# Two-layer modulated network: attention with gated convolution, Hyena mixing and MLPs

A Trainium2 kernel in raw Bass, and a series of changes to it. Each change is traced through the code, then its result is given.

The sync engine streams each weight unit into `w_raw` in four groups, scalar copies them into `w_hi`, and vector and gpsimd form the remainders in `w_lo`, so the tensor engine multiplies split operands into the four `acc` banks. A startup phase runs four `startup` calls, which build windowed filters in `win` and `filt`, transform them into the `aux` banks, copy them to `kout` and store them to `k_dram`. Norms feed `modulate`, a pipeline in which vector writes four slots of `summed`, scalar makes the high half of the activation and vector the low half. Each engine runs its own program, and named semaphores such as `filt_made`, `kf_full`, `k_stored`, `xn_ready`, `nrm_hi`, `normed` and `mv_ready` order the work between them.

## The inputs

The reference program's inputs, by name, type and shape:

~~~text
x: float32 [1, 256, 2048]
c: float32 [1, 2048]
ctx: float32 [1, 256, 2048]
c_ctx: float32 [2048]
mod_w: float32 [2, 2048, 12288]
mod_b: float32 [2, 12288]
norm_mix_g: float32 [2, 2048]
norm_ffn_g: float32 [2, 2048]
ffn_w1: float32 [2, 2048, 8192]
ffn_w2: float32 [2, 8192, 2048]
ev_w_in: float32 [1, 2048, 4608]
ev_q_norm: float32 [1, 128]
ev_k_norm: float32 [1, 128]
ev_conv_w: float32 [1, 3, 1024]
ev_w_out: float32 [1, 2048, 2048]
od_w_in: float32 [1, 2048, 6144]
od_conv_w: float32 [1, 3, 6144]
od_conv_b: float32 [1, 6144]
od_f_w1: float32 [1, 33, 64]
od_f_b1: float32 [1, 64]
od_f_freq: float32 [1, 64]
od_f_w2: float32 [1, 64, 64]
od_f_b2: float32 [1, 64]
od_f_w3: float32 [1, 64, 4096]
od_f_decay: float32 [1, 4096]
od_skip: float32 [1, 2048]
od_w_out: float32 [1, 2048, 2048]
final_g: float32 [2048]
~~~

## The kernel

This version passes the check below. Parts that the changes do not touch are left out, as marked.

~~~python
import math
from contextlib import ExitStack
import concourse.bass as bass
import numpy as np
from concourse import mybir
ALU = mybir.AluOpType
ACT = mybir.ActivationFunctionType
AX = mybir.AxisListType
F32 = mybir.dt.float32
F32R = mybir.dt.float32r
ds = bass.ds
P = 128
D_MODEL = 2048
T = 256
NCH = D_MODEL // P
HEAD_DIM = 128
N_Q = 8
N_KV = 2
ATTN_W = N_Q * HEAD_DIM
KV_W = N_KV * HEAD_DIM
CONV_W = D_MODEL - ATTN_W
KV_HI = ATTN_W + 2 * KV_W
D_FF = 4 * D_MODEL
GRID_W = 64
BANDS = 16
FEMB = 1 + 2 * BANDS
FHID = 64
EPS = 1e-6
SCALE = HEAD_DIM ** -0.5
NF = 2 * T
TWO_PI = 2 * math.pi
U_KV = 0
U_Q = 1
U_CONV = 3
U_EVOUT = 9
U_F0 = 13
U_D = 45
U_ODOUT = 57
U_F1 = 61
U_END = 93
START = 8
MU_F0 = 12
MU_D = 32
MU_F1 = 36
def share(n, units, mods):
    return [(c // 8, c % 8) for c in range(n * mods * 8 // units, (n + 1) * mods * 8 // units)]
def chunks_of(tiles):
    return [(m, 2 * i + c) for m, i in tiles for c in range(2)]
def ends(tiles):
    return next((m for m, i in tiles if i == 7), None)
VEC = {}
NVEC = 0
# ... lines 53 to 57 left out
TAB = {}
NTAB = 0
# ... lines 60 to 62 left out
SCR = 7168
NORM_STEPS = (17, 34, 51, 119, 136, 204)
ROT_INDEX = {0: 0, 2: 1, 3: 2, 4: 3, 5: 4}
TWO_PI_PARTS = (6.28125, 0.0019350051879882812, 3.0199159795074593e-07)
ROUND = 1.5 * 2.0 ** 23
PI_IN = 3.1415925
class Steps:
    def __init__(self, eng, sem):
        self.eng, self.sem, self.base, self.n = eng, sem, 0, 0
    def done(self, ins):
        ins.then_inc(self.sem, 1)
        self.n += 1
        return self.base + self.n
    def wait(self, mark):
        self.eng.wait_ge(self.sem, mark)
    def last(self):
        return self.base + self.n
    def loop(self, count, per, start=0):
        return _StepsLoop(self, count, per, start)
class _StepsLoop:
    def __init__(self, steps, count, per, start):
        self.s, self.count, self.per, self.start = steps, count, per, start
    def __enter__(self):
        s = self.s
        self.base0 = s.base + s.n
        self.cm = s.eng.Fori(self.start, self.start + self.count)
        i = self.cm.__enter__()
        s.base, s.n = (i - self.start) * self.per + self.base0 if self.start else i * self.per + self.base0, 0
        return i
    def __exit__(self, *e):
        s = self.s
        if e[0] is None:
            assert s.n == self.per, (s.n, self.per)
        r = self.cm.__exit__(*e)
        s.base, s.n = self.base0 + self.count * self.per, 0
        return r
def kernel_body(nc, x_in, ctx_in, vec_in, tab_in, rope_in, inv_in, small_in, fw3_in, decay_in,
                    mod_w, ffn_w1, ffn_w2, ev_w_in, ev_w_out, od_w_in, od_w_out, out):
    stack = ExitStack()
    with stack:
        def sb(name, shape, dt=F32):
            return stack.enter_context(nc.sbuf_tensor(name, shape, dt))
        def sem(name):
            return stack.enter_context(nc.semaphore(name))
# ... lines 107 to 128 left out
        acc = [stack.enter_context(nc.psum_tensor(f"acc{i}", [P, 512], F32)) for i in range(4)]
        aux = [stack.enter_context(nc.psum_tensor(f"aux{i}", [P, 512], F32)) for i in range(4)]
        k_dram = nc.dram_tensor("k_freq", [4, P, 4, 512], F32, kind="Internal").ap()
        def v_(name, a=0, n=None):
            o, m = VEC[name]
            return vec[:, o + a:o + a + (m if n is None else n)]
# ... lines 135 to 137 left out
        inv = late[:, :].rearrange("p (r t) -> p r t", r=4)
        rope = late
        fh = late[0:FHID + 1, 0:2 * T].rearrange("p (i t) -> p i t", i=2)
        feats = late[0:FEMB, 2 * T:3 * T + FHID]
        fw2 = late[0:FHID, 3 * T + FHID:3 * T + 2 * FHID]
        ctx_raw = scr[:, 0:4096].rearrange("p (k t) -> p k t", k=NCH)
        f_sum = scr[:, 4096:5120].rearrange("p (t c) -> p t c", t=2)
        f_dif = scr[:, 5120:6144].rearrange("p (t c) -> p t c", t=2)
        rows = scr[0:2, 6144:7168].rearrange("p (i n) -> p i n", i=2)
        mlp_t = scr[0:FHID, 6144:7168].rearrange("p (i t) -> p i t", i=4)
        win = worked[:, :, :].rearrange("p (i f) t -> p i (f t)", i=2)
        filt = summed[:, :, :].rearrange("p f t -> p (f t)")[:, 0:1024].rearrange("p (i c) -> p i c", i=2)
        kout = [m_acc, m_out]
        qT = scr[:, 0:2048].rearrange("p (h t) -> p h t", h=N_Q)
        kT = scr[:, 2048:3072].rearrange("p (g s) -> p g s", g=N_KV)
        vtok = scr[:, 3072:4096].rearrange("p (g k d) -> p g k d", g=N_KV, k=4)
        prob = scr[:, 4096:5120].rearrange("p (i s) -> p i s", i=2)
        probT = scr[:, 5120:7168].rearrange("p (i k t) -> p i k t", i=2, k=4)
        vT = scr[:, 5120:6144].rearrange("p (g s) -> p g s", g=N_KV)
        hsq = scr[:, 4096:5120].rearrange("p (i s) -> p i s", i=2)
        diag = scr[:, 6144:7168].rearrange("p (i s) -> p i s", i=2)
        c_blk = scr[:, 4096:5120].rearrange("p (f t) -> p f t", f=4)
        y_blk = scr[:, 5120:6144].rearrange("p (f t) -> p f t", f=4)
        def pair(n):
            return kT[:, :, n * T:n * T + T] if n < 2 else qT[:, 2 * n - 4:2 * n - 2, :]
# ... lines 163 to 169 left out
        def center_of(slot):
            return summed[:, slot, 1:T + 1]
        def V(name):
            return slice(VEC[name][0], VEC[name][0] + 1)
        def x_items(shift):
            return [(x, rstd, gm, lambda k: mv[:, shift + k:shift + k + 1], act_a, k) for k in range(NCH)]
        ctx_items = [i for k in range(NCH) for i in
# ... lines 177 to 219 left out
        b_val = sem("b_val")
        b_hi = sem("b_hi")
        b_made = sem("b_made")
        z_full = sem("z_full")
        arg_ready = sem("arg_ready")
        sin_done = sem("sin_done")
        abs_done = sem("abs_done")
        h_full = sem("h_full")
        win_ready = sem("win_ready")
        filt_made = sem("filt_made")
        kf_full = sem("kf_full")
        kout_ready = sem("kout_ready")
        k_stored = [sem(f"k_stored{i}") for i in range(2)]
        hsq_ready = sem("hsq_ready")
        hsum_full = sem("hsum_full")
        hvar_ready = sem("hvar_ready")
        hroot_ready = sem("hroot_ready")
        hdiag_ready = sem("hdiag_ready")
        hbc_full = sem("hbc_full")
        hn_ready = sem("hn_ready")
        rot_full = sem("rot_full")
        head_ready = sem("head_ready")
        vt_full = sem("vt_full")
        vt_ready = sem("vt_ready")
        s_full = sem("s_full")
# ... lines 245 to 261 left out
        def _(sp):
            sp.dma_start(vec[:, :], vec_in).then_inc(consts_in, 16)
            sp.dma_start(tab[:, :], tab_in).then_inc(consts_in, 16)
            sp.dma_start(late[0:FHID + 1, :], small_in).then_inc(small_landed, 16)
            def raw_free(u, kg):
                if kg == 3:
                    sp.wait_ge(row_full, u)
                else:
                    sp.wait_ge(raw_used, u * 3 + (kg - 2))
            def mod_tiles(tiles):
                for (mu, mrow, mcol, m_first), i in tiles:
                    if not (m_first and i < 2):
                        sp.wait_ge(m_steps, mu * 16 + (2 * i - 2))
                    sp.dma_start(m_raw[:, i % 2, :].rearrange("p (c n) -> p c n", c=2),
                                 mod_w[ds(mrow + 256 * i, 256), ds(mcol, 512)]
                                 .rearrange("(c p) n -> p c n", p=P)).then_inc(m_landed[i % 2], 16)
            def unit(u, w, row, col, own=(), before=(), first=False):
                for kg in range(4):
                    if first:
                        raw_free(START, kg)
                    else:
                        sp.wait_ge((lo_even, lo_odd)[kg % 2], (u - 1) * 2 + (kg // 2 + 1))
                    sp.dma_start(w_raw[:, kg, :].rearrange("p (c n) -> p c n", c=4),
                                 w[ds(row + kg * 512, 512), ds(col, 512)].rearrange("(c p) n -> p c n", p=P))\
                        .then_inc(landed[kg], 16)
                    mod_tiles(before[2 * kg + 2:2 * kg + 4] if kg < 3 else own[0:2])
            def mod0(mu, first=False):
                return [((mu, 0, mu * 512 + 8 * 512, first), i) for i in range(8)]
            def mod1(mu):
                return [((mu, D_MODEL, mu * 512 - 16 * 512, False), i) for i in range(8)]
            def mods(mu, tiles):
                return [(mod0 if isinstance(mu, int) and mu + m < 16 else mod1)(mu + m)[i] for m, i in tiles]
            def mod_block(u, first=False):
                for kg in range(4):
                    if not first:
                        raw_free(u, kg)
                    sp.dma_start(w_raw[:, kg, :].rearrange("p (c n) -> p c n", c=4),
                                 mod_w[kg * 512:kg * 512 + 512, ds(u * 512, 512)]
                                 .rearrange("(c p) n -> p c n", p=P)).then_inc(landed[kg], 16)
            mod_block(0, True)
            sp.dma_start(x[:, :, :], x_in).then_inc(x_landed, 16)
            mod_block(1)
            sp.dma_start(ctx_raw, ctx_in).then_inc(ctx_landed, 16)
            with sp.Fori(2, START) as i:
                mod_block(i)
            sp.wait_ge(h_full, 8)
            unit(U_KV, ev_w_in, 0, ATTN_W, mod0(0, True), first=True)
            unit(U_Q, ev_w_in, 0, 0, mod0(1), mod0(0))
# ... lines 310 to 325 left out
            def mlp1(q, u, mod=None):
                unit(u, ffn_w1, D_MODEL, q * 2048, mod(0) if mod else ())
                with sp.Fori(1, 4) as m:
                    unit(u + m, ffn_w1, D_MODEL, q * 2048 + m * 512, mod(m) if mod else (), mod(m - 1) if mod else ())
                unit(u + 4, ffn_w2, q * 2048 + D_FF, 0, (), mod(3) if mod else ())
                with sp.Fori(1, 4) as m:
                    unit(u + m + 4, ffn_w2, q * 2048 + D_FF, m * 512)
# ... lines 333 to 335 left out
            def hyena(j, before):
                for n, col in enumerate((1, 2, 0)):
                    unit(j * 3 + (U_D - 3 + n), od_w_in, 0, j * 512 + (col * D_MODEL - 512),
                         mods(j + (MU_D - 1), share(n, 3, 1)),
                         mods(j + (MU_D - 1), share(n - 1, 3, 1)) if n else before)
# ... lines 341 to 349 left out
            for n in range(4):
                sp.wait_ge(out_ready, 4 * n + 4)
                sp.dma_start(out[:, 4 * n:4 * n + 4, :], scr[:, 1024 * n:1024 * n + 1024]
                             .rearrange("p (k t) -> p k t", k=4)).then_inc(out_stored, 16)
            sp.wait_ge(out_stored, 64)
        @block.gpsimd
        def _(pool):
            def lo(u, kg, first=False):
# ... lines 358 to 362 left out
                pool.tensor_tensor(w_lo[:, 1, :], w_raw[:, kg, :], w_hi[:, 1, :].bitcast(F32),
                                   ALU.subtract).then_inc(lo_odd, 1)
            lo(0, 1, True)
            with pool.Fori(0, U_END - 1) as u:
# ... lines 367 to 370 left out
        def _(pe):
            def gemm(u, rhs, ready=None, with_ctx=False, mid=None, first=False, n=T):
                for kg in range(4):
                    pe.wait_ge(hi_done, u * 4 + (kg + 1))
                    if ready is not None:
                        s, base, per = ready
                        pe.wait_ge(s, base + per * 4 * (kg + 1))
                    for part, w_part, parts in (("hi", w_hi, (0, n)), ("lo", w_lo, (0,))):
                        if part == "lo":
# ... lines 380 to 401 left out
            def mod_sum(mu):
                pe.wait_ge(m_steps, mu * 16 + 16)
                for ft in range(4):
                    mm = pe.matmul(aux[3][:, ft:ft + 1], m_out[:, ft * P:ft * P + P], ones[:, 0:1],
                                   start=True, stop=True)
                mm.then_inc(m_sum, 1)
# ... lines 408 to 436 left out
            def spectrum(j):
                pe.wait_ge(filt_made, j * 2 + 2)
                for r in range(4):
                    for tt in range(2):
                        mm = pe.matmul(aux[r][:, :], fwd[:, tt, r * P:r * P + P],
                                       (f_sum if r < 2 else f_dif)[:, tt, :], start=(tt == 0), stop=(tt == 1))
                    mm.then_inc(kf_full, 1)
# ... lines 444 to 461 left out
            def startup(j, first=False, rows_made=False):
                for tt in range(2):
                    if not rows_made:
                        mod_rows(j * 2 + tt, tt, first)
                    filters(j, tt, first)
                    mod_turn(j * 2 + tt, tt, first)
                spectrum(j)
# ... lines 469 to 484 left out
            with pe.Fori(0, 2) as m:
                gemm(m + U_Q, act_a)
                pe.wait_ge(mv_ready, m + 1)
                mod_sum(m + 1)
            pe.wait_ge(mv_ready, 3)
            for g in range(N_KV):
                for kc in range(4):
# ... lines 492 to 518 left out
            def scores(i):
                h, qt = divmod(i, 2)
                if i >= 2:
                    pe.wait_ge(exp_done, i - 1)
                pe.matmul(aux[i % 2][:, :], qT[:, h, qt * P:qt * P + P], kT[:, h // 4, :],
                          start=True, stop=True).then_inc(s_full, 1)
            def turn(i):
                pe.wait_ge(p_ready, i + 1)
                if i >= 2:
                    pe.wait_ge(pt_copied, i - 1)
                for kc in range(4):
                    mm = pe.transpose(acc[i % 2][:, kc * P:kc * P + P], prob[:, i % 2, kc * P:kc * P + P], ident)
                mm.then_inc(pt_full, 1)
# ... lines 532 to 552 left out
            with pe.Fori(0, 2) as j:
                for n in range(3):
                    gemm(j * 3 + (U_CONV + n), act_a)
                    pe.wait_ge(mv_ready, j * 3 + (3 + n))
                    mod_sum(j * 3 + (3 + n))
            with pe.Fori(0, 3) as m:
                gemm(m + U_EVOUT, act_b, (b_made, 0, 1))
                pe.wait_ge(mv_ready, m + 9)
                mod_sum(m + 9)
            gemm(U_EVOUT + 3, act_b)
            norm(2)
            with pe.Fori(0, 4) as q:
                for n in range(8):
# ... lines 566 to 568 left out
                    if end is not None:
                        pe.wait_ge(mv_ready, q * 5 + (MU_F0 + end))
                        mod_sum(q * 5 + (MU_F0 + end))
            norm(3)
            def inverse(j):
                pe.wait_ge(yf_ready, j * 2 + 2)
                for ct in range(4):
                    for r in range(4):
                        mm = pe.matmul(aux[ct // 2][:, ct % 2 * T:ct % 2 * T + T], yf[:, r, ct * P:ct * P + P],
                                       inv[:, r, :], start=(r == 0), stop=(r == 3))
                    mm.then_inc(y_full, 1)
            def turn(j):
                pe.wait_ge(u_ready, j * 4 + 4)
                pe.wait_ge(b_made, j * 4 + 80)
                for tt in range(2):
                    for ft in range(4):
                        mm = pe.transpose(aux[tt][:, ft * P:ft * P + P], u_blk[:, ft, tt * P:tt * P + P], ident)
                    mm.then_inc(ut_full, 1)
            def hyena(j, first=False):
                for n in range(3):
                    gemm(j * 3 + (U_D + n), act_a, (normed, 48, 1),
                         mid=(None if first else (lambda: inverse(j - 1)), None, lambda: turn(j))[n])
                pe.wait_ge(ut_ready, j * 2 + 2)
                pe.wait_ge(mv_ready, j + MU_D)
                mod_sum(j + MU_D)
                pe.wait_ge(mv_ready, j + (MU_D + 1))
                for r in range(4):
                    for tt in range(2):
                        mm = pe.matmul(aux[r][:, :], fwd[:, tt, r * P:r * P + P], uT[:, tt, :],
                                       start=(tt == 0), stop=(tt == 1))
                    mm.then_inc(u_full, 1)
            pe.wait_ge(inv_landed, 16)
            hyena(0, True)
            with pe.Fori(1, 4) as j:
                hyena(j)
            gemm(U_ODOUT, act_b, (b_made, 80, 1), mid=lambda: inverse(3))
            with pe.Fori(1, 4) as m:
                gemm(m + U_ODOUT, act_b)
            norm(4)
            def mlp1(q, mods):
                with pe.Fori(0, 4) as m:
                    gemm(q * 8 + m + U_F1, act_a, (normed, 64, 1))
                    if mods:
                        pe.wait_ge(mv_ready, m + MU_F1)
                        mod_sum(m + MU_F1)
                with pe.Fori(0, 4) as m:
# ... lines 615 to 620 left out
        def _(dve):
            own = Steps(dve, dve_s)
            TT, TS, STT = dve.tensor_tensor, dve.tensor_scalar, dve.scalar_tensor_tensor
            def lo(u, kg, first=False):
                dve.wait_ge(hi_done, u * 4 + (kg + 1))
                if not first:
                    dve.wait_ge(ws_free, u * 3 + kg // 2)
                TT(w_lo[:, 0, :], w_raw[:, kg, :], w_hi[:, 0, :].bitcast(F32), ALU.subtract).then_inc(lo_even, 1)
            def mod_chunks(chunks, first):
                for mu, k in chunks:
# ... lines 631 to 644 left out
            def body(u, evac, mod=None, chunks=None, mod_first=False, mid=None, last=False):
                if chunks is None:
                    chunks = [(mod, k) for k in range(16)] if mod is not None else []
                quarter = len(chunks) // 4
                mod_chunks(chunks[:quarter], mod_first)
                lo(u, 2)
                if mid:
                    mid()
                rest = 12 if len(chunks) == 16 else len(chunks)
                mod_chunks(chunks[quarter:rest], mod_first)
                if not last:
                    lo(u + 1, 0)
                mod_chunks(chunks[rest:], mod_first)
                evac()
                if mod is not None:
                    dve.wait_ge(m_sum, mod + 1)
                    TT(mv[:, ds(mod * 4 + 32, 4)], aux[3][:, 0:4], vec[:, ds(mod * 4 + (VEC["mod_b"][0] + 32), 4)],
                       ALU.add).then_inc(mv_ready, 1)
            def fetch(u, ft, dst):
                dve.wait_ge(psum_full, u * 4 + (ft + 1))
                dve.tensor_copy(dst, acc[ft][:, 0:T]).then_inc(psum_free, 1)
            def center(ft):
                return summed[:, ft, 1:T + 1]
            def low(dst, b):
                for ft in range(4):
                    dve.wait_ge(b_hi, b + (ft + 1))
                    c = dst(ft)
                    TT(act_b[:, c, T:2 * T], worked[:, ft, :], act_b[:, c, 0:T].bitcast(F32), ALU.subtract)\
                        .then_inc(b_made, 1)
# ... lines 674 to 681 left out
            def clear_squares(n17):
                dve.wait_ge(sq_steps, n17) if not (isinstance(n17, int) and n17 == 0) else None
                dve.memset(sq_sum[:, :], 0.0).then_inc(sq_steps, 1)
            def add_squares(step, sq, slots):
                for i, slot in enumerate(slots):
                    dve.wait_ge(sq_act, sq + (i + 1))
                    dve.wait_ge(sq_steps, step + i)
                    TT(sq_sum[:, :], sq_sum[:, :], worked[:, slot, :], ALU.add).then_inc(sq_steps, 1)
            def residual(u, m, gate, xu, step):
                for ft in range(4):
                    dve.wait_ge(psum_full, u * 4 + (ft + 1))
                    xc = x[:, ds(m * 4 + ft, 1), :].rearrange("p o t -> p (o t)")
                    STT(out=xc, in0=acc[ft][:, 0:T], scalar=mv[:, ds(m * 4 + (gate + ft), 1)], in1=xc,
                        op0=ALU.mult, op1=ALU.add).then_inc(psum_free, 1)
                add_squares(step, xu * 4 + 32, range(4))
            def root(width, src, n, full, var, rootr, div):
                dve.wait_ge(full, n)
                s = [stat[:, i, 0:width] for i in range(6)]
                TS(s[0], src, 1.0 / div, EPS, ALU.mult, ALU.add).then_inc(var, 1)
                dve.wait_ge(rootr, n if var is var_ready else 1)
                own.wait(own.done(dve.reciprocal(s[2], s[1])))
                own.wait(own.done(TT(s[3], s[2], s[2], ALU.mult)))
                own.wait(own.done(TT(s[4], s[3], s[0], ALU.mult)))
                own.wait(own.done(TS(s[5], s[4], -0.5, 1.5, ALU.mult, ALU.add)))
                own.wait(own.done(TT(s[3], s[2], s[5], ALU.mult)))
            def norm(n):
                root(2, aux[0][:, 0:2], n + 1, ms_full, var_ready, root_ready, D_MODEL)
                for tt in range(2):
                    ins = TS(sq_sum[:, tt * P:tt * P + P], ident, stat[:, 3, tt:tt + 1], None, ALU.mult)
                ins.then_inc(diag_ready, 1)
            def modulate(base, items, n_rstd):
                dve.wait_ge(rstd_ready, n_rstd)
                for i in range(len(items) + 2):
                    if i < len(items):
                        src, r, _, _, dst, k = items[i]
                        TT(center(i % 4), src[:, k, :], r[:, :], ALU.mult).then_inc(xn_ready, 1)
                    if i >= 2:
                        _, _, _, _, dst, k = items[i - 2]
                        dve.wait_ge(nrm_hi, base + i - 1)
                        TT(dst[:, k, T:2 * T], worked[:, (i - 2) % 4, :], dst[:, k, 0:T].bitcast(F32), ALU.subtract)\
                            .then_inc(normed, 1)
            def gain(dst, scale, g):
                own.wait(own.done(STT(out=dst[:, :], in0=scale, scalar=1.0, in1=g, op0=ALU.add, op1=ALU.mult)))
            dve.wait_ge(expc, 1)
            own.wait(own.done(TS(silu[:, 2, :], silu[:, 1, :], 1.0, None, ALU.add)))
            own.wait(own.done(dve.reciprocal(silu[:, 1, :], silu[:, 2, :])))
            TT(silu[:, 0, :], vec[:, 0:32], silu[:, 1, :], ALU.mult).then_inc(silu_ready, 1)
            dve.wait_ge(silu_ready, 1)
            for layer in range(2):
                dve.wait_ge(z_full, layer + 1)
                z, k1, k2 = mlp_t[:, 0, :], mlp_t[:, 1, :], mlp_t[:, 3, :]
                own.wait(own.done(TS(z, aux[2 + layer][0:FHID, 0:T], vec[0:FHID, V("f_b%d" % (layer + 1))],
                                     vec[0:FHID, V("f_freq")], ALU.add, ALU.mult)))
                own.wait(own.done(TS(k1, z, 1 / TWO_PI, ROUND, ALU.mult, ALU.add)))
                own.wait(own.done(TS(k2, k1, ROUND, None, ALU.subtract)))
                for part in TWO_PI_PARTS:
                    own.wait(own.done(STT(out=z, in0=k2, scalar=-part, in1=z, op0=ALU.mult, op1=ALU.add)))
                TS(k1, z, -PI_IN, PI_IN, ALU.max, ALU.min).then_inc(arg_ready, 1)
            def first_modulation(u, tt):
                dve.wait_ge(row_turned, u + 1)
                dve.tensor_copy(mc[:, :, ds(u * 4, 4)], acc[2 + tt][:, 0:8].rearrange("p (f s) -> p s f", s=2))\
                    .then_inc(mc_ready, 1)
            def windowed(j, tt):
                dve.wait_ge(win_ready, j * 2 + (tt + 1))
                for i in range(2):
                    mark = own.done(STT(out=filt[:, i, :], in0=win[:, i, :], scalar=0.05, in1=aux[i][:, :],
                                        op0=ALU.add, op1=ALU.mult))
                own.wait(mark)
                own.done(TT(f_sum[:, tt, :], filt[:, 0, :], filt[:, 1, :], ALU.add))
                TT(f_dif[:, tt, :], filt[:, 0, :], filt[:, 1, :], ALU.subtract).then_inc(filt_made, 1)
            def startup(j):
                for tt in range(2):
                    windowed(j, tt)
                    first_modulation(j * 2 + tt, tt)
# ... lines 756 to 765 left out
            for s in range(2):
                mark = own.done(TT(mc[:, s, :], mc[:, s, :], vec[:, VEC["mod_b"][0]:VEC["mod_b"][0] + 32], ALU.add))
            own.wait(mark)
            gain(gm, mc[:, 0, 16:32], v_("mix_g", 0, 16))
            gain(gmc, mc[:, 1, 16:32], v_("mix_g", 0, 16))
            dve.wait_ge(filt_made, 8)
            own.done(dve.memset(summed[:, :, 0:1], 0.0))
            own.wait(own.done(dve.memset(summed[:, :, T + 1:T + 2], 0.0)))
            lo(0, 0, True)
            modulate(0, ctx_items, 2)
            dve.wait_ge(normed, 32)
            for s in k_stored:
                dve.wait_ge(s, 128)
            def keys_values():
                for ft in range(4):
                    fetch(U_KV, ft, (kT if ft < 2 else vT)[:, ft % 2, 0:T])
                for ft in range(4):
                    dve.wait_ge(ctx_full, ft + 1)
                    dve.tensor_copy((kT if ft < 2 else vT)[:, ft % 2, T:2 * T], aux[ft][:, 0:T])\
                        .then_inc(ctx_free, 1)
            body(U_KV, keys_values, 0, mod_first=True)
            def queries(m):
                for ft in range(4):
                    fetch(m + U_Q, ft, qT[:, ds(m * 4 + ft, 1), :].rearrange("p o t -> p (o t)"))
            with own.loop(2, 0) as m:
# ... lines 791 to 794 left out
            def diagonals(n):
                if n >= 2:
                    dve.wait_ge(hbc_full, n - 1)
                for i in range(4):
                    ins = TS(diag[:, n % 2, i * P:i * P + P], ident, stat[:, 3, 4 * n + i:4 * n + i + 1], None, ALU.mult)
                ins.then_inc(hdiag_ready, 1)
            def two(ap):
                return ap.rearrange("p (i t) -> p i t", i=2)
            def rotate(n):
                m = ROT_INDEX[n]
                dve.wait_ge(rot_full, m + 1)
                tmp = two(worked[:, :, :].rearrange("p f t -> p (f t)")[:, m % 2 * 512:m % 2 * 512 + 512])
                own.done(TT(tmp, two(acc[2 + m % 2][:, :]), sin2, ALU.mult))
                own.wait(own.done(TT(pair(n), pair(n), cos2, ALU.mult)))
                TT(pair(n), pair(n), tmp, ALU.add).then_inc(head_ready, 1)
            diagonals(0)
            for n in range(6):
# ... lines 812 to 819 left out
            def largest(i):
                p = i % 2
                dve.wait_ge(s_full, i + 1)
                own.wait(own.done(dve.tensor_reduce(hstat[:, p:p + 1], aux[p][:, :], AX.X, ALU.max)))
                TS(hstat[:, 2 + p:3 + p], hstat[:, p:p + 1], -SCALE, None, ALU.mult).then_inc(negmax_ready, 1)
            def normalize(i):
                p = i % 2
                dve.wait_ge(exp_done, i + 1)
                own.wait(own.done(dve.reciprocal(hstat[:, 6 + p:7 + p], hstat[:, 4 + p:5 + p])))
                TS(prob[:, p, :], prob[:, p, :], hstat[:, 6 + p:7 + p], None, ALU.mult).then_inc(p_ready, 1)
            def head_low(h):
                dve.wait_ge(b_hi, h + 1)
                TT(act_b[:, h, T:2 * T], acc[2 + h % 2][:, 0:T], act_b[:, h, 0:T].bitcast(F32), ALU.subtract)\
                    .then_inc(b_made, 1)
# ... lines 834 to 841 left out
            head_low(N_Q - 1)
            def conv(dst, src_ft, weights, bias):
                for ft in range(4):
                    s = summed[:, ft, :]
# ... lines 846 to 850 left out
                for k, a in ((0, 0), (2, 2)):
                    marks = own.last() - 3
                    for ft in range(4):
                        own.wait(marks + ft)
                        own.done(STT(out=dst(ft), in0=summed[:, ft, a:a + T], scalar=vec[:, ds(weights(k) + ft, 1)],
                                     in1=dst(ft), op0=ALU.mult, op1=ALU.add))
            def gate_c(j):
                for ft in range(4):
                    fetch(j * 3 + U_CONV, ft, c_blk[:, ft, :])
            def conv_u(j):
# ... lines 861 to 863 left out
                for ft in range(4):
                    dve.wait_ge(psum_free, u * 4 + (ft + 1))
                    mark = own.done(TT(center(ft), center(ft), c_blk[:, ft, :], ALU.mult))
                own.wait(mark)
                conv(lambda ft: y_blk[:, ft, :], None, lambda k: j * 4 + (VEC["ev_conv"][0] + 8 * k), None)
            def gate_b(j):
                u = j * 3 + (U_CONV + 2)
                for ft in range(4):
                    fetch(u, ft, center(ft))
                own.wait(own.last())
                for ft in range(4):
                    dve.wait_ge(psum_free, u * 4 + (ft + 1))
                    TT(worked[:, ft, :], center(ft), y_blk[:, ft, :], ALU.mult).then_inc(b_val, 1)
                low(lambda ft: ds(j * 4 + (8 + ft), 1), j * 4 + 8)
            with own.loop(2, 16) as j:
# ... lines 879 to 884 left out
            def next_input(n, base, layer, shift, g):
                norm(n)
                gain(gm, mv[:, shift + 16:shift + 32], v_(g, 16 * layer, 16))
                modulate(base, x_items(shift), n + 1)
# ... lines 889 to 913 left out
            def od_conv(dst, col, j):
                conv(dst, None, lambda k: j * 4 + (VEC["od_conv"][0] + 48 * k + col), j * 4 + (VEC["od_conv_b"][0] + col))
            def load_sums(u):
                for ft in range(4):
                    fetch(u, ft, center(ft))
                dve.wait_ge(psum_free, u * 4 + 4)
            def x1_in(j):
                load_sums(j * 3 + U_D)
                od_conv(lambda ft: u_blk[:, ft, :], 16, j)
            def v_in(j):
                load_sums(j * 3 + (U_D + 1))
                od_conv(lambda ft: worked[:, ft, :], 32, j)
                marks = own.last() - 3
                for ft in range(4):
                    own.wait(marks + ft)
                    TT(u_blk[:, ft, :], u_blk[:, ft, :], worked[:, ft, :], ALU.mult).then_inc(u_ready, 1)
            def x0_in(j):
                load_sums(j * 3 + (U_D + 2))
                od_conv(lambda ft: x0_blk[:, ft, :], 0, j)
            def product(j):
                dve.wait_ge(u_full, j * 4 + 4)
                flat = worked[:, :, :].rearrange("p f t -> p (f t)")
                for hf in range(2):
# ... lines 937 to 944 left out
                    b = own.done(TT(t1, aux[2 + hf][:, :], kr, ALU.mult))
                    own.wait(a)
                    own.done(TT(yf[:, hf, :], yf[:, hf, :], t0, ALU.subtract))
                    own.wait(b)
                    TT(yf[:, 2 + hf, :], yf[:, 2 + hf, :], t1, ALU.add).then_inc(yf_ready, 1)
            def convolved(j):
                for ct in range(4):
# ... lines 952 to 954 left out
                for ct in range(4):
                    own.wait(mark - 3 + ct)
                    TT(worked[:, ct, :], center(ct), x0_blk[:, ct, :], ALU.mult).then_inc(b_val, 1)
                low(lambda ft: ds(j * 4 + ft, 1), j * 4 + 80)
            def hyena(j, first=False):
                for n, evac in enumerate((x1_in, v_in, x0_in)):
                    body(j * 3 + (U_D + n), lambda: evac(j), j + MU_D if n == 2 else None,
                         [(j + MU_D, k) for _, k in chunks_of(share(n, 3, 1))],
                         mid=None if n or first else (lambda: convolved(j - 1)))
                product(j)
# ... lines 965 to 979 left out
            for k in range(NCH):
                if k >= 4:
                    dve.wait_ge(out_ready, k - 3)
                TT(center(k % 4), x[:, k, :], rstd[:, :], ALU.mult).then_inc(xn_ready, 1)
        @block.scalar
        def _(act):
            own = Steps(act, act_s)
            def f(out_, in_, func, **kw):
                return act.activation(out_, in_, func, **kw)
            def hi(u, kg, first=False):
                act.wait_ge(landed[kg], u * 16 + (16 * START + 16))
                if not first:
                    act.wait_ge(hi_used, u * 4 + (kg - 1))
                    act.wait_ge((lo_even, lo_odd)[kg % 2], u * 2 + kg // 2)
                f(w_hi[:, kg % 2, :], w_raw[:, kg, :], ACT.Copy).then_inc(hi_done, 1)
            def body(u, evac=None, mid=None, late_mid=None, last=False):
                hi(u, 2)
                if mid:
                    mid()
                hi(u, 3)
                if late_mid:
                    late_mid()
                if not last:
                    hi(u + 1, 0)
                    hi(u + 1, 1)
                if evac:
                    evac()
            def high(dst, val):
                for ft in range(4):
                    act.wait_ge(b_val, val + (ft + 1))
                    f(act_b[:, dst(ft), 0:T], worked[:, ft, :], ACT.Copy).then_inc(b_hi, 1)
            def squares(u, m):
                for ft in range(4):
                    act.wait_ge(psum_free, u * 4 + (ft + 1))
                    f(worked[:, ft, :], x[:, ds(m * 4 + ft, 1), :].rearrange("p o t -> p (o t)"), ACT.Square)\
                        .then_inc(sq_act, 1)
            def norm(n, dst):
                act.wait_ge(var_ready, n + 1)
                f(stat[:, 1, 0:2], stat[:, 0, 0:2], ACT.Sqrt).then_inc(root_ready, 1)
                act.wait_ge(bc_full, n + 1)
                f(dst[:, :], aux[1][:, 0:T], ACT.Copy).then_inc(rstd_ready, 1)
            def modulate(base, items):
                for i in range(len(items) + 1):
                    if i < len(items):
                        _, _, g, shift, _, k = items[i]
                        act.wait_ge(xn_ready, base + i + 1)
                        mark = own.done(f(worked[:, i % 4, :], summed[:, i % 4, 1:T + 1], ACT.Identity,
                                          scale=g[:, k:k + 1], bias=shift(k)))
                    if i >= 1:
                        dst, k = items[i - 1][4:6]
                        own.wait(mark - 1 if i < len(items) else mark)
                        f(dst[:, k, 0:T], worked[:, (i - 1) % 4, :], ACT.Copy).then_inc(nrm_hi, 1)
            def load_w3(j):
                act.dma_start(m_raw[0:FHID, 0, :].rearrange("p (s c) -> p s c", s=2),
                              fw3_in[:, :, ds(j * 512, 512)]).then_inc(w3_landed, 16)
                act.dma_start(m_raw[FHID:FHID + 1, 0, :].rearrange("p (s c) -> p s c", s=2),
                              decay_in[:, :, ds(j * 512, 512)]).then_inc(w3_landed, 16)
            load_w3(0)
            act.wait_ge(consts_in, 32)
            f(silu[:, 1, :], vec[:, 0:32], ACT.Exp, scale=-1.0).then_inc(expc, 1)
            act.wait_ge(small_landed, 16)
            act.wait_ge(arg_ready, 1)
            f(mlp_t[:, 2, :], mlp_t[:, 1, :], ACT.Sin).then_inc(sin_done, 1)
            act.wait_ge(arg_ready, 2)
            f(fh[0:FHID, 0, :], mlp_t[:, 1, :], ACT.Sin).then_inc(sin_done, 1)
            act.wait_ge(sin_done, 2)
            f(fh[0:FHID, 1, 1:T], fh[0:FHID, 0, 0:T - 1], ACT.Copy).then_inc(sin_done, 1)
            def startup(j, first=False, final=False):
                for tt in range(2):
                    if tt == 0:
                        act.wait_ge(w3_landed, j * 32 + 32)
                        f(m_raw[FHID:FHID + 1, 0, :], m_raw[FHID:FHID + 1, 0, :], ACT.Abs).then_inc(abs_done, 1)
                    u = j * 2 + tt
                    act.wait_ge(row_full, u + 1)
                    if not first:
                        act.wait_ge(row_turned, u - 1)
                    f(rows[:, tt, :], acc[tt][0:2, :], ACT.Copy).then_inc(row_copied, 1)
                    act.wait_ge(h_full, u + 1)
                    if not (first and tt == 0):
                        act.wait_ge(filt_made, u)
                    own.done(f(win[:, 0, :], aux[2][:, :], ACT.Exp))
                    f(win[:, 1, :], aux[3][:, :], ACT.Exp).then_inc(win_ready, 1)
                if not final:
                    load_w3(j + 1)
                for r in range(4):
                    act.wait_ge(kf_full, j * 4 + (r + 1))
                    if not (first and r < 2):
                        act.wait_ge(k_stored[r % 2], j * 32 + 16 * (r // 2))
                    f(kout[r % 2][:, :], aux[r][:, :], ACT.Copy).then_inc(kout_ready, 1)
                    act.wait_ge(kout_ready, j * 4 + (r + 1))
                    act.dma_start(k_dram[ds(j, 1), :, r, :].rearrange("o p c -> (o p) c"), kout[r % 2][:, :])\
                        .then_inc(k_stored[r % 2], 16)
            startup(0, first=True)
            for n in range(2):
                act.wait_ge((x_landed, ctx_landed)[n], 16)
                if n == 0:
                    act.wait_ge(filt_made, 2)
                src = (x, ctx_raw)[n]
                for k in range(NCH):
                    if k >= 4 or n:
                        act.wait_ge(sq_steps, 17 * n + k - 2 if k >= 4 else 17)
                    f(worked[:, k % 4, :], src[:, k, :], ACT.Square).then_inc(sq_act, 1)
                norm(n, (rstd, sq_sum)[n])
            with own.loop(2, 2, 1) as j:
                startup(j)
            startup(3, final=True)
            hi(0, 0, True)
            hi(0, 1, True)
            for s in k_stored:
                act.wait_ge(s, 128)
            act.dma_start(rope[:, 0:2 * T + P], rope_in).then_inc(rope_landed, 16)
            modulate(0, ctx_items)
            body(U_KV)
            with act.Fori(0, 2) as m:
                body(m + U_Q)
            act.wait_ge(psum_free, 4 * U_CONV)
            for g in range(N_KV):
                act.wait_ge(vt_full, g + 1)
                f(vtok[:, g, :, :].rearrange("p k d -> p (k d)"), acc[g][:, :], ACT.Copy).then_inc(vt_ready, 1)
            for n in range(6):
                if n >= 2:
                    act.wait_ge(hsum_full, n - 1)
# ... lines 1102 to 1118 left out
            def head_high(h):
                act.wait_ge(o_full, h + 1)
                f(act_b[:, h, 0:T], acc[2 + h % 2][:, 0:T], ACT.Copy).then_inc(b_hi, 1)
            for i in range(2 * N_Q):
                exponent(i)
# ... lines 1124 to 1151 left out
            def y_high(j):
                high(lambda ft: ds(j * 4 + ft, 1), j * 4 + 72)
            def turned(j):
                for tt in range(2):
                    act.wait_ge(ut_full, j * 2 + (tt + 1))
                    f(uT[:, tt, :], aux[tt][:, :], ACT.Copy).then_inc(ut_ready, 1)
            def hyena(j, first=False):
                for n in range(3):
# ... lines 1160 to 1178 left out
            for k in range(NCH):
                act.wait_ge(xn_ready, 80 + k + 1)
                f(scr[:, k * T:k * T + T], center_of(k % 4), ACT.Copy, scale=v_("final_g", k, 1)).then_inc(out_ready, 1)
def constants():
    f4 = np.float32
# ... lines 1184 to 1214 left out
def kernel(**inputs):
# ... lines 1216 to 1219 left out
    def chunked(a):
        return np.ascontiguousarray(a.reshape(T, NCH, P).transpose(2, 1, 0))
    def columns(a):
        return a.reshape(-1, P).T
# ... lines 1224 to 1251 left out
    args = [nc.dram_tensor(n, a.shape, mybir.dt.from_np(a.dtype), kind="ExternalInput").ap()
            for n, a in arrays.items()]
    args.append(nc.dram_tensor("out", (P, NCH, T), F32, kind="ExternalOutput").ap())
# ... lines 1255 to 1259 left out
~~~

## The check

Each version is built for the chip and then run in the instruction-level simulator with its race detector on. The run must end, and the outputs must be finite and agree with the reference within bounds. A version can fail by a data race (a PSUM bank conflict among them), a semaphore race, a deadlock, NaN or inf, wrong values, a read of memory that it has not written, or a refusal by the build. The simulator fills memory that was never written with NaN and refuses most reads of bytes that still belong to an earlier tile.

## Change 1, to the kernel above

~~~diff
--- before.py
+++ after.py
@@ -1073,7 +1073,8 @@
             for n in range(2):
                 act.wait_ge((x_landed, ctx_landed)[n], 16)
                 if n == 0:
-                    act.wait_ge(filt_made, 2)
+                    for stored in k_stored[2:]:
+                        act.wait_ge(stored, 16)
                 src = (x, ctx_raw)[n]
                 for k in range(NCH):
                     if k >= 4 or n:
@@ -1086,7 +1087,7 @@
             hi(0, 0, True)
             hi(0, 1, True)
             for s in k_stored:
-                act.wait_ge(s, 128)
+                act.wait_ge(s, 64)
             act.dma_start(rope[:, 0:2 * T + P], rope_in).then_inc(rope_landed, 16)
             modulate(0, ctx_items)
             body(U_KV)
~~~

The change replaces scalar's wait on `filt_made` before the first `ACT.Square` pass with waits over `k_stored[2:]`, and lowers its `k_stored` wait before the `rope` load from 128 to 64. Two things are to be checked: whether every read of `win` has finished before the squares overwrite `worked`, and whether what scalar does after the lowered wait needs no store beyond the count of 64.

`win` is a view of `worked`. Vector's `windowed` reads it into `filt`, passes `own.wait(mark)`, and ends with the `f_dif` subtraction that raises `filt_made`. `k_stored` has two members, so `k_stored[2:]` is empty and emits no wait. Before the squares, though, scalar's `startup(0, first=True)` waited for `kf_full` 1 to 4, which `spectrum(0)` raises only after `pe.wait_ge(filt_made, j * 2 + 2)`, that is 2. Both reads of `win` have ended; the dropped wait was already implied.

Each `k_stored` semaphore receives two stores in each of four calls, 8 × 16 = 128. The copies for `r` 2 and 3 of `startup(3, final=True)` waited for 3 * 32 + 16 = 112, so the wait at 64 passes at once, with only the last store of each buffer still open. Those two read `m_acc` and `m_out`.

Scalar then writes `late`, the `dst` activations of `ctx_items`, `worked` and `w_hi`, which the stores do not touch. Its `hi(1, 0)` inside `body(U_KV)` needs `lo_even` at 2, from vector's `lo(0, 2)`, which follows vector's own `dve.wait_ge(s, 128)`. All later scalar work stands behind every store.

Verdict: it passes the check.

Result: the version passed the check.

## Change 2, to the kernel above

~~~diff
--- before.py
+++ after.py
@@ -591,8 +591,9 @@
                 pe.wait_ge(ut_ready, j * 2 + 2)
                 pe.wait_ge(mv_ready, j + MU_D)
                 mod_sum(j + MU_D)
-                pe.wait_ge(mv_ready, j + (MU_D + 1))
                 for r in range(4):
+                    if r == 3:
+                        pe.wait_ge(mv_ready, j + (MU_D + 1))
                     for tt in range(2):
                         mm = pe.matmul(aux[r][:, :], fwd[:, tt, r * P:r * P + P], uT[:, tt, :],
                                        start=(tt == 0), stop=(tt == 1))
~~~

The change moves the tensor engine's wait on `mv_ready` at `j + (MU_D + 1)` from before the whole spectrum loop in `hyena` to just before its `r == 3` matmuls. Two things are to be checked: whether the earlier readers of `aux[0]`, `aux[1]` and `aux[2]` are finished before those banks are written, and whether vector's read of the `mod_sum` columns precedes the overwrite of `aux[3]`.

`pe.wait_ge(ut_ready, j * 2 + 2)` still precedes the loop, and scalar's `turned` raises `ut_ready` with the copies that read `aux[0]` and `aux[1]`. `turn(j)` itself waited for `b_made` at `j * 4 + 80`, the last step of vector's `convolved(j - 1)`. `aux[2]` is read by `product(j - 1)`, which raises `yf_ready` after `own.wait(b)` for each half, and `inverse(j - 1)` waited for both. At j = 0 the kept wait for `mv_ready` 32 stands behind vector's earlier reads, and `normed` up to 64 stands behind `norm(3)`. The three banks are free.

`mod_sum(j + MU_D)` fills four columns of `aux[3]`; vector reads `aux[3][:, 0:4]` in the addition that raises `mv_ready` to `mod + 1`, here j + 33. The moved wait asks exactly that, ahead of the only matmuls of this loop that write `aux[3]`.

The matmuls of r = 0 to 2 can now run during that read. Each `[P, 512]` F32 tensor fills one 2 KiB bank, so by the Trainium skill's PSUM page they do not collide. Vector needs `u_full` only in `product(j)`, after `mv_ready`, so no circle forms.

Verdict: it passes the check.

Result: the version passed the check.

## Change 3, on top of change 1

~~~diff
--- before.py
+++ after.py
@@ -147,7 +147,7 @@
         mlp_t = scr[0:FHID, 6144:7168].rearrange("p (i t) -> p i t", i=4)
         win = worked[:, :, :].rearrange("p (i f) t -> p i (f t)", i=2)
         filt = summed[:, :, :].rearrange("p f t -> p (f t)")[:, 0:1024].rearrange("p (i c) -> p i c", i=2)
-        kout = [m_acc, m_out]
+        kout = [m_acc[:, :], m_out[:, :]] + [worked[:, 2 * i:2 * i + 2, :].rearrange("p f t -> p (f t)") for i in range(2)]
         qT = scr[:, 0:2048].rearrange("p (h t) -> p h t", h=N_Q)
         kT = scr[:, 2048:3072].rearrange("p (g s) -> p g s", g=N_KV)
         vtok = scr[:, 3072:4096].rearrange("p (g k d) -> p g k d", g=N_KV, k=4)
@@ -229,7 +229,7 @@
         filt_made = sem("filt_made")
         kf_full = sem("kf_full")
         kout_ready = sem("kout_ready")
-        k_stored = [sem(f"k_stored{i}") for i in range(2)]
+        k_stored = [sem(f"k_stored{i}") for i in range(4)]
         hsq_ready = sem("hsq_ready")
         hsum_full = sem("hsum_full")
         hvar_ready = sem("hvar_ready")
@@ -281,6 +281,8 @@
                         raw_free(START, kg)
                     else:
                         sp.wait_ge((lo_even, lo_odd)[kg % 2], (u - 1) * 2 + (kg // 2 + 1))
+                    if first and kg == 2:
+                        sp.wait_ge(kout_ready, 16)
                     sp.dma_start(w_raw[:, kg, :].rearrange("p (c n) -> p c n", c=4),
                                  w[ds(row + kg * 512, 512), ds(col, 512)].rearrange("(c p) n -> p c n", p=P))\
                         .then_inc(landed[kg], 16)
@@ -591,8 +593,9 @@
                 pe.wait_ge(ut_ready, j * 2 + 2)
                 pe.wait_ge(mv_ready, j + MU_D)
                 mod_sum(j + MU_D)
-                pe.wait_ge(mv_ready, j + (MU_D + 1))
                 for r in range(4):
+                    if r == 3:
+                        pe.wait_ge(mv_ready, j + (MU_D + 1))
                     for tt in range(2):
                         mm = pe.matmul(aux[r][:, :], fwd[:, tt, r * P:r * P + P], uT[:, tt, :],
                                        start=(tt == 0), stop=(tt == 1))
@@ -713,13 +716,14 @@
                 dve.wait_ge(rstd_ready, n_rstd)
                 for i in range(len(items) + 2):
                     if i < len(items):
-                        src, r, _, _, dst, k = items[i]
-                        TT(center(i % 4), src[:, k, :], r[:, :], ALU.mult).then_inc(xn_ready, 1)
+                        src, r, g, _, dst, k = items[i]
+                        STT(out=center(i % 4), in0=src[:, k, :], scalar=g[:, k:k + 1], in1=r[:, :],
+                            op0=ALU.mult, op1=ALU.mult).then_inc(xn_ready, 1)
                     if i >= 2:
-                        _, _, _, _, dst, k = items[i - 2]
+                        _, _, _, shift, dst, k = items[i - 2]
                         dve.wait_ge(nrm_hi, base + i - 1)
-                        TT(dst[:, k, T:2 * T], worked[:, (i - 2) % 4, :], dst[:, k, 0:T].bitcast(F32), ALU.subtract)\
-                            .then_inc(normed, 1)
+                        STT(out=dst[:, k, T:2 * T], in0=center((i - 2) % 4), scalar=shift(k),
+                            in1=dst[:, k, 0:T].bitcast(F32), op0=ALU.add, op1=ALU.subtract).then_inc(normed, 1)
             def gain(dst, scale, g):
                 own.wait(own.done(STT(out=dst[:, :], in0=scale, scalar=1.0, in1=g, op0=ALU.add, op1=ALU.mult)))
             dve.wait_ge(expc, 1)
@@ -775,7 +779,7 @@
             modulate(0, ctx_items, 2)
             dve.wait_ge(normed, 32)
             for s in k_stored:
-                dve.wait_ge(s, 128)
+                dve.wait_ge(s, 64)
             def keys_values():
                 for ft in range(4):
                     fetch(U_KV, ft, (kT if ft < 2 else vT)[:, ft % 2, 0:T])
@@ -1019,16 +1023,9 @@
                 act.wait_ge(bc_full, n + 1)
                 f(dst[:, :], aux[1][:, 0:T], ACT.Copy).then_inc(rstd_ready, 1)
             def modulate(base, items):
-                for i in range(len(items) + 1):
-                    if i < len(items):
-                        _, _, g, shift, _, k = items[i]
-                        act.wait_ge(xn_ready, base + i + 1)
-                        mark = own.done(f(worked[:, i % 4, :], summed[:, i % 4, 1:T + 1], ACT.Identity,
-                                          scale=g[:, k:k + 1], bias=shift(k)))
-                    if i >= 1:
-                        dst, k = items[i - 1][4:6]
-                        own.wait(mark - 1 if i < len(items) else mark)
-                        f(dst[:, k, 0:T], worked[:, (i - 1) % 4, :], ACT.Copy).then_inc(nrm_hi, 1)
+                for i, (_, _, _, shift, dst, k) in enumerate(items):
+                    act.wait_ge(xn_ready, base + i + 1)
+                    f(dst[:, k, 0:T], summed[:, i % 4, 1:T + 1], ACT.Identity, bias=shift(k)).then_inc(nrm_hi, 1)
             def load_w3(j):
                 act.dma_start(m_raw[0:FHID, 0, :].rearrange("p (s c) -> p s c", s=2),
                               fw3_in[:, :, ds(j * 512, 512)]).then_inc(w3_landed, 16)
@@ -1057,18 +1054,21 @@
                     act.wait_ge(h_full, u + 1)
                     if not (first and tt == 0):
                         act.wait_ge(filt_made, u)
+                    if tt == 0 and not first:
+                        for stored in k_stored[2:]:
+                            act.wait_ge(stored, j * 16)
                     own.done(f(win[:, 0, :], aux[2][:, :], ACT.Exp))
                     f(win[:, 1, :], aux[3][:, :], ACT.Exp).then_inc(win_ready, 1)
                 if not final:
                     load_w3(j + 1)
                 for r in range(4):
                     act.wait_ge(kf_full, j * 4 + (r + 1))
-                    if not (first and r < 2):
-                        act.wait_ge(k_stored[r % 2], j * 32 + 16 * (r // 2))
-                    f(kout[r % 2][:, :], aux[r][:, :], ACT.Copy).then_inc(kout_ready, 1)
+                    if not first:
+                        act.wait_ge(k_stored[r], j * 16)
+                    f(kout[r], aux[r][:, :], ACT.Copy).then_inc(kout_ready, 1)
                     act.wait_ge(kout_ready, j * 4 + (r + 1))
-                    act.dma_start(k_dram[ds(j, 1), :, r, :].rearrange("o p c -> (o p) c"), kout[r % 2][:, :])\
-                        .then_inc(k_stored[r % 2], 16)
+                    act.dma_start(k_dram[ds(j, 1), :, r, :].rearrange("o p c -> (o p) c"), kout[r])\
+                        .then_inc(k_stored[r], 16)
             startup(0, first=True)
             for n in range(2):
                 act.wait_ge((x_landed, ctx_landed)[n], 16)
~~~

The change gives the spectrum stores four buffers and semaphores, folds gain and shift into vector's `modulate`, shortens scalar's, delays one weight load and moves an `mv_ready` wait. Two things are to be checked: whether stores from the `worked` halves of `kout` finish before `worked` is rewritten, and whether each `center` slot in `modulate` has had its last read before item `i + 4` overwrites it.

With four members, `k_stored[2:]` names two semaphores, each raised by 16 per `startup` from a store of one half of `worked`. The first squares wait for 16, the `ACT.Exp` writes of `startup(j)` wait for `j * 16`, and the wait before the `rope` load asks 64, the total of four calls. The copies into the halves follow `kf_full`, hence vector's reads of `win`. These stores finish in time.

In vector's `modulate`, item 0 is written to `center(0)` at i = 0. At i = 2 vector itself reads that slot through `in0=center((i - 2) % 4)` and raises `normed`. At i = 4 vector writes `center(0)` again. The only wait between is `nrm_hi` at `base + 2`, at i = 3. It proves that scalar finished items 0 and 1, and so that vector wrote them, but it says nothing of the read, which vector issued after both writes.

No line in the loop waits for `normed`, so this write to `summed` is unordered against that read: a data race. Two vector instructions stand between, and the Trainium skill's VectorE page says one removes the same-engine read-after-write hazard measured there; it measures no write after a read, and the detector asks for a wait.

Verdict: it fails with a data race.

Result: the version failed with a data race.

~~~text
RaceCondition: Single-core race (core 0)
WRITE(summed) without proper synchronization with prior op READ(summed) which is DVE instruction #118, but this WRITE is only synchronized with DVE instructions through #116.
Prior Instruction I-9461 : DVE TensorScalarPtr wait:S[nrm_hi]>=1 out=[dt.float32r@act_a_set+256:[[8192, 128], [1, 256]]] in=[dt.float32@summed_set+1:[[1032, 128], [1, 256]], dt.float32@mc_set:[[64, 128], [1, 1]], dt.float32@act_a_set:[[8192, 128], [1, 256]]] op0=AluOpType.add reverse0=False op1=AluOpType.subtract reverse1=False apply_transpose=False is_tensor_scalar_addr=False is_scalar_tensor_tensor=True is_tensor_tensor_scan=False negate_second_output=False  update:S[normed]++1
[cut]
~~~

## Change 4, on top of change 1

~~~diff
--- before.py
+++ after.py
@@ -147,7 +147,7 @@
         mlp_t = scr[0:FHID, 6144:7168].rearrange("p (i t) -> p i t", i=4)
         win = worked[:, :, :].rearrange("p (i f) t -> p i (f t)", i=2)
         filt = summed[:, :, :].rearrange("p f t -> p (f t)")[:, 0:1024].rearrange("p (i c) -> p i c", i=2)
-        kout = [m_acc, m_out]
+        kout = [m_acc[:, :], m_out[:, :]] + [worked[:, 2 * i:2 * i + 2, :].rearrange("p f t -> p (f t)") for i in range(2)]
         qT = scr[:, 0:2048].rearrange("p (h t) -> p h t", h=N_Q)
         kT = scr[:, 2048:3072].rearrange("p (g s) -> p g s", g=N_KV)
         vtok = scr[:, 3072:4096].rearrange("p (g k d) -> p g k d", g=N_KV, k=4)
@@ -1019,16 +1019,9 @@
                 act.wait_ge(bc_full, n + 1)
                 f(dst[:, :], aux[1][:, 0:T], ACT.Copy).then_inc(rstd_ready, 1)
             def modulate(base, items):
-                for i in range(len(items) + 1):
-                    if i < len(items):
-                        _, _, g, shift, _, k = items[i]
-                        act.wait_ge(xn_ready, base + i + 1)
-                        mark = own.done(f(worked[:, i % 4, :], summed[:, i % 4, 1:T + 1], ACT.Identity,
-                                          scale=g[:, k:k + 1], bias=shift(k)))
-                    if i >= 1:
-                        dst, k = items[i - 1][4:6]
-                        own.wait(mark - 1 if i < len(items) else mark)
-                        f(dst[:, k, 0:T], worked[:, (i - 1) % 4, :], ACT.Copy).then_inc(nrm_hi, 1)
+                for i, (_, _, _, shift, dst, k) in enumerate(items):
+                    act.wait_ge(xn_ready, base + i + 1)
+                    f(dst[:, k, 0:T], summed[:, i % 4, 1:T + 1], ACT.Identity, bias=shift(k)).then_inc(nrm_hi, 1)
             def load_w3(j):
                 act.dma_start(m_raw[0:FHID, 0, :].rearrange("p (s c) -> p s c", s=2),
                               fw3_in[:, :, ds(j * 512, 512)]).then_inc(w3_landed, 16)
@@ -1057,6 +1050,9 @@
                     act.wait_ge(h_full, u + 1)
                     if not (first and tt == 0):
                         act.wait_ge(filt_made, u)
+                    if tt == 0 and not first:
+                        for stored in k_stored[2:]:
+                            act.wait_ge(stored, j * 16)
                     own.done(f(win[:, 0, :], aux[2][:, :], ACT.Exp))
                     f(win[:, 1, :], aux[3][:, :], ACT.Exp).then_inc(win_ready, 1)
                 if not final:
~~~

The change extends `kout` with two views of `worked`, makes scalar's `modulate` write `dst` directly from `summed` with a bias, and adds waits over `k_stored[2:]` in `startup`. Two things are to be checked: whether the high half in `dst[:, k, 0:T]` carries the gain `g`, and whether the `worked` slot that vector's `modulate` reads holds the value whose high half was written.

Scalar's new line passes `summed[:, i % 4, 1:T + 1]` through `ACT.Identity` with `bias=shift(k)` and no `scale`. The tuple's gain field is unpacked as `_`. Vector's side is untouched and fills `center(i % 4)` with `src[:, k, :]` times `r[:, :]` alone. The high half in `dst[:, k, 0:T]` is therefore the normalised input plus shift, with the gain applied nowhere.

Vector's low half is still `worked[:, (i - 2) % 4, :]` minus that high half. In the version it starts from, scalar's `modulate` wrote the slot first; now neither `modulate` writes `worked`. In the first pass the slots hold the `ACT.Exp` results of `startup(3, final=True)`, since `win` spans all of `worked`. High plus low then equals those old exponentials, and `gemm` multiplies `w_hi` by both halves, `(0, n)`.

The ordering survives: `xn_ready`, `nrm_hi` and `normed` still rise once per item, and vector has waited for `nrm_hi` at `base + 2` before item 4 reuses slot 0. `k_stored[2:]` is empty and `kout[r % 2]` reaches only the first two entries. The run ends, with wrong activations in every modulated projection.

Verdict: it gives wrong values.

Result: the version gave wrong values.

~~~text
output 0 (1, 256, 2048): relative error 1.336e+00 (under 2e-2 is asked for); farthest at (0, 154, 317): -233.90054321289062 for 43.441070556640625
~~~

## Change 5, on top of change 2

~~~diff
--- before.py
+++ after.py
@@ -147,7 +147,7 @@
         mlp_t = scr[0:FHID, 6144:7168].rearrange("p (i t) -> p i t", i=4)
         win = worked[:, :, :].rearrange("p (i f) t -> p i (f t)", i=2)
         filt = summed[:, :, :].rearrange("p f t -> p (f t)")[:, 0:1024].rearrange("p (i c) -> p i c", i=2)
-        kout = [m_acc, m_out]
+        kout = [m_acc[:, :], m_out[:, :]] + [worked[:, 2 * i:2 * i + 2, :].rearrange("p f t -> p (f t)") for i in range(2)]
         qT = scr[:, 0:2048].rearrange("p (h t) -> p h t", h=N_Q)
         kT = scr[:, 2048:3072].rearrange("p (g s) -> p g s", g=N_KV)
         vtok = scr[:, 3072:4096].rearrange("p (g k d) -> p g k d", g=N_KV, k=4)
@@ -229,7 +229,7 @@
         filt_made = sem("filt_made")
         kf_full = sem("kf_full")
         kout_ready = sem("kout_ready")
-        k_stored = [sem(f"k_stored{i}") for i in range(2)]
+        k_stored = [sem(f"k_stored{i}") for i in range(4)]
         hsq_ready = sem("hsq_ready")
         hsum_full = sem("hsum_full")
         hvar_ready = sem("hvar_ready")
@@ -281,6 +281,8 @@
                         raw_free(START, kg)
                     else:
                         sp.wait_ge((lo_even, lo_odd)[kg % 2], (u - 1) * 2 + (kg // 2 + 1))
+                    if first and kg == 2:
+                        sp.wait_ge(kout_ready, 16)
                     sp.dma_start(w_raw[:, kg, :].rearrange("p (c n) -> p c n", c=4),
                                  w[ds(row + kg * 512, 512), ds(col, 512)].rearrange("(c p) n -> p c n", p=P))\
                         .then_inc(landed[kg], 16)
@@ -714,13 +716,16 @@
                 dve.wait_ge(rstd_ready, n_rstd)
                 for i in range(len(items) + 2):
                     if i < len(items):
-                        src, r, _, _, dst, k = items[i]
-                        TT(center(i % 4), src[:, k, :], r[:, :], ALU.mult).then_inc(xn_ready, 1)
+                        src, r, g, _, dst, k = items[i]
+                        if i >= 4:
+                            dve.wait_ge(normed, base + i - 3)
+                        STT(out=center(i % 4), in0=src[:, k, :], scalar=g[:, k:k + 1], in1=r[:, :],
+                            op0=ALU.mult, op1=ALU.mult).then_inc(xn_ready, 1)
                     if i >= 2:
-                        _, _, _, _, dst, k = items[i - 2]
+                        _, _, _, shift, dst, k = items[i - 2]
                         dve.wait_ge(nrm_hi, base + i - 1)
-                        TT(dst[:, k, T:2 * T], worked[:, (i - 2) % 4, :], dst[:, k, 0:T].bitcast(F32), ALU.subtract)\
-                            .then_inc(normed, 1)
+                        STT(out=dst[:, k, T:2 * T], in0=center((i - 2) % 4), scalar=shift(k),
+                            in1=dst[:, k, 0:T].bitcast(F32), op0=ALU.add, op1=ALU.subtract).then_inc(normed, 1)
             def gain(dst, scale, g):
                 own.wait(own.done(STT(out=dst[:, :], in0=scale, scalar=1.0, in1=g, op0=ALU.add, op1=ALU.mult)))
             dve.wait_ge(expc, 1)
@@ -776,7 +781,7 @@
             modulate(0, ctx_items, 2)
             dve.wait_ge(normed, 32)
             for s in k_stored:
-                dve.wait_ge(s, 128)
+                dve.wait_ge(s, 64)
             def keys_values():
                 for ft in range(4):
                     fetch(U_KV, ft, (kT if ft < 2 else vT)[:, ft % 2, 0:T])
@@ -1020,16 +1025,9 @@
                 act.wait_ge(bc_full, n + 1)
                 f(dst[:, :], aux[1][:, 0:T], ACT.Copy).then_inc(rstd_ready, 1)
             def modulate(base, items):
-                for i in range(len(items) + 1):
-                    if i < len(items):
-                        _, _, g, shift, _, k = items[i]
-                        act.wait_ge(xn_ready, base + i + 1)
-                        mark = own.done(f(worked[:, i % 4, :], summed[:, i % 4, 1:T + 1], ACT.Identity,
-                                          scale=g[:, k:k + 1], bias=shift(k)))
-                    if i >= 1:
-                        dst, k = items[i - 1][4:6]
-                        own.wait(mark - 1 if i < len(items) else mark)
-                        f(dst[:, k, 0:T], worked[:, (i - 1) % 4, :], ACT.Copy).then_inc(nrm_hi, 1)
+                for i, (_, _, _, shift, dst, k) in enumerate(items):
+                    act.wait_ge(xn_ready, base + i + 1)
+                    f(dst[:, k, 0:T], summed[:, i % 4, 1:T + 1], ACT.Identity, bias=shift(k)).then_inc(nrm_hi, 1)
             def load_w3(j):
                 act.dma_start(m_raw[0:FHID, 0, :].rearrange("p (s c) -> p s c", s=2),
                               fw3_in[:, :, ds(j * 512, 512)]).then_inc(w3_landed, 16)
@@ -1058,18 +1056,21 @@
                     act.wait_ge(h_full, u + 1)
                     if not (first and tt == 0):
                         act.wait_ge(filt_made, u)
+                    if tt == 0 and not first:
+                        for stored in k_stored[2:]:
+                            act.wait_ge(stored, j * 16)
                     own.done(f(win[:, 0, :], aux[2][:, :], ACT.Exp))
                     f(win[:, 1, :], aux[3][:, :], ACT.Exp).then_inc(win_ready, 1)
                 if not final:
                     load_w3(j + 1)
                 for r in range(4):
                     act.wait_ge(kf_full, j * 4 + (r + 1))
-                    if not (first and r < 2):
-                        act.wait_ge(k_stored[r % 2], j * 32 + 16 * (r // 2))
-                    f(kout[r % 2][:, :], aux[r][:, :], ACT.Copy).then_inc(kout_ready, 1)
+                    if not first:
+                        act.wait_ge(k_stored[r], j * 16)
+                    f(kout[r], aux[r][:, :], ACT.Copy).then_inc(kout_ready, 1)
                     act.wait_ge(kout_ready, j * 4 + (r + 1))
-                    act.dma_start(k_dram[ds(j, 1), :, r, :].rearrange("o p c -> (o p) c"), kout[r % 2][:, :])\
-                        .then_inc(k_stored[r % 2], 16)
+                    act.dma_start(k_dram[ds(j, 1), :, r, :].rearrange("o p c -> (o p) c"), kout[r])\
+                        .then_inc(k_stored[r], 16)
             startup(0, first=True)
             for n in range(2):
                 act.wait_ge((x_landed, ctx_landed)[n], 16)
~~~

The change gives the spectrum stores four buffers and semaphores, moves gain and shift into vector's `modulate` with a `normed` wait, shortens scalar's, and delays one weight load. Two things are to be checked: whether each `k_stored` semaphore reaches every count that vector and scalar wait for, and whether the first `startup`'s stores from `worked` have finished before the `ACT.Square` pass writes there.

Each of the four `k_stored` semaphores receives one store per `startup`, 4 × 16 = 64 in all. `startup(j)` asks `j * 16`, up to 48, and vector asks 64; both counts are reached. Scalar's loop before the `rope` load still asks `act.wait_ge(s, 128)`, which 64 never meets. Scalar would stop there, and vector's `modulate` would wait for an `nrm_hi` that is never raised. This second fault lies after `startup(3, final=True)`, later than the place below.

In `startup(0, first=True)` the copies for `r` 2 and 3 write the two halves of `worked`, and `act.dma_start` sends each to `k_dram`. Scalar then waits for `x_landed` and `act.wait_ge(filt_made, 2)`. `spectrum(0)` needed `filt_made` at 2 before raising any `kf_full`, so that wait passes at once and says nothing about the stores.

At n = 0 and k = 0 no `sq_steps` wait applies, and `ACT.Square` writes `worked[:, 0, :]`, part of `kout[2]`. Nothing has waited for `k_stored[2]`, and by the Trainium skill's DMA page only the full 16 marks completion. The write races with the store's read, and on a chip squares could land in `k_dram`.

Verdict: it fails with a data race.

Result: the version failed with a data race.

~~~text
RaceCondition: Single-core race (core 0)
WRITE(worked) without proper synchronization with prior op READ(worked) that updates k_stored2 to 16, but this WRITE only waited on k_stored2 >= 0. The prior op is SDMA packets on HWDGE queue of Activation (qActDynamicHW) engines 0,1,2,3,4,5,6,7,8,9,10,11,12,13,14,15 (#6 on engine 0).
Prior Instruction I-14297 : ACT DMACopy wait:S[kout_ready]>=3 out=[dt.float32@k_freq_set+1024:[[2048, 128], [1, 512]]] in=[dt.float32@worked_set:[[1024, 128], [1, 512]]] queue=qActDynamicHW mode=Copy oob_is_err=True cce_op=AluOpType.bypass single_packet=False ant_dge_precooked=True  update:S[k_stored2]+=16
[cut]
~~~
